# A change to a kernel

A Trainium2 kernel in Tile. Each change is traced through the code before it is run; then its result is given, and at the end why.

## The inputs

From the reference program:

~~~python
D_MODEL = 2048
BATCH = 1
SEQ = 256
DEPTH = 1
DEC_BATCH = 1
DEC_SEQ = 512
PAST_LEN = 128
H_A = 8
DK_A = 128
DV_A = 128
W_A = H_A * DV_A
CONV_DIM = 2 * H_A * DK_A + H_A * DV_A
KCONV = 5
CHUNK = 64
H_B = 8
Q_LORA = 1536
KV_LORA = 512
D_NOPE = 128
D_ROPE = 64
DV_B = 128
W_B = H_B * DV_B
Q_BLOCK = 128
ROPE_THETA = 10000.0
EPS = 1e-6
IN_SPLITS = (CONV_DIM, W_A, H_A, H_A, H_A, H_A, Q_LORA, KV_LORA, D_ROPE, W_B, D_MODEL, D_MODEL)
N_IN = sum(IN_SPLITS)
kernel_name = 'hybrid_gdn_mla_gated_encoder'
_drawn_inputs = setup_inputs
def setup_inputs(seed: int = 0) -> dict:
    key = jax.random.key(seed)
    ks = jax.random.split(key, 24)
    nrm = lambda k, shape, fan: jax.random.normal(k, shape, jnp.float32) * (fan ** -0.5)
    gain = lambda k, shape: 1.0 + 0.02 * jax.random.normal(k, shape, jnp.float32)
    def dt_bias(k):
        dt = jnp.exp(jax.random.uniform(k, (DEPTH, H_A), jnp.float32) * (math.log(0.1) - math.log(0.001)) + math.log(0.001))
        return dt + jnp.log(-jnp.expm1(-dt))
    def a_log(k):
        return jnp.log(jax.random.uniform(k, (DEPTH, H_A), jnp.float32, 1.0, 16.0))
    return {
        'x_prompt': jax.random.normal(ks[0], (BATCH, SEQ, D_MODEL), jnp.float32),
        'x_sample': jax.random.normal(ks[1], (DEC_BATCH, DEC_SEQ, D_MODEL), jnp.float32),
        'norm_in': gain(ks[2], (DEPTH, D_MODEL)),
        'w_in': nrm(ks[3], (DEPTH, D_MODEL, N_IN), D_MODEL),
        'conv_w': nrm(ks[4], (DEPTH, KCONV, CONV_DIM), KCONV),
        'a_log_f': a_log(ks[5]),
        'dt_bias_f': dt_bias(ks[6]),
        'a_log_b': a_log(ks[7]),
        'dt_bias_b': dt_bias(ks[8]),
        'o_norm_a': gain(ks[9], (DEPTH, DV_A)),
        'q_a_norm': gain(ks[10], (DEPTH, Q_LORA)),
        'w_q_b': nrm(ks[11], (DEPTH, Q_LORA, H_B * (D_NOPE + D_ROPE)), Q_LORA),
        'kv_a_norm': gain(ks[12], (DEPTH, KV_LORA)),
        'w_kv_b': nrm(ks[13], (DEPTH, KV_LORA, H_B * (D_NOPE + DV_B)), KV_LORA),
        'w_pa': nrm(ks[14], (DEPTH, W_A, D_MODEL), W_A),
        'w_pb': nrm(ks[15], (DEPTH, W_B, D_MODEL), W_B),
        'w_out': nrm(ks[16], (DEPTH, D_MODEL, D_MODEL), D_MODEL),
        'norm_f': gain(ks[17], (D_MODEL,)),
    }
def setup_inputs(seed=0):
    import zlib
    import numpy as np
    out = dict(_drawn_inputs(seed))
    spreads = {}
    factors = {'norm_in': 5.514, 'o_norm_a': 28.193, 'q_a_norm': 8.0, 'kv_a_norm': 8.0, 'norm_f': 7.974}
    for name, (base, spread) in spreads.items():
        noise = np.random.default_rng([zlib.crc32(name.encode()), seed]).standard_normal(out[name].shape)
        drawn = base * np.exp(spread * noise) if base else spread * noise
        out[name] = __import__('jax').numpy.asarray(drawn.astype(out[name].dtype))
    for name, factor in factors.items():
        out[name] = (out[name] * factor).astype(out[name].dtype)
    return out
~~~

## The kernel

This version passes the check below. Parts that the changes do not touch are left out, as marked.

~~~python
from contextlib import ExitStack
import numpy as np
import concourse.bass as bass
import concourse.tile as tile
from concourse import mybir
F32 = mybir.dt.float32
F32R = mybir.dt.float32r
AF = mybir.ActivationFunctionType
ALU = mybir.AluOpType
AX = mybir.AxisListType
PSUM = bass.MemoryType.PSUM
DRAM = bass.MemoryType.DRAM
P = 128
T = 768
NS = 512
D = 2048
KT = D // P
H = 8
NCH = T // P
SEQS = ((0, 1, 2, 3), (4, 5))
EPS = 1e-6
HALVES = ((0, 512), (512, 256))
HT = T // 2
CW = 512
WAIT = 3000.0
STEP = 2700.0
PACE = 51000.0
PAUSE = 1000.0
HASTE = 1200.0
LAST = 8
OTHERS = range(78, 87)
FIRST = 6
def order():
    conv, lat = list(range(0, 24, 2)), list(range(32, 48, 2))
    silu, rest = [24, 26, 28, 30, 48, 50, 52, 54], list(range(56, OTHERS[0], 2))
    out, between = lat[:FIRST], lat[FIRST:] + silu + rest
    for c in conv:
        out += [c, between.pop(0)]
    out += between
    return out[:-1] + [87] + out[-1:]
PAIRS = order()
class Layer:
    def __init__(self, tc, a):
        self.tc, self.nc, self.a = tc, tc.nc, a
        self.es = ExitStack()
        self.lo_turn = self.turn = 0
        self.clock = 0.0
        self.tasks = []
        self.count = 0
        self.last_pe = self.floor = None
        self.heads_on = False
        self.nosync = mybir.DependencyInfo(mybir.DependencyClass.NoSync, mybir.DependencyReason.DATA)
    def pin(self, ins, cost):
        self.last_pe = ins.ins.name
        self.clock += cost
    def here_on(self, ins):
        self.tc.add_manual_dep(ins.ins, self.last_pe, self.nosync, reason="order")
    def after_floor(self, ins):
        if self.floor is not None:
            self.tc.add_manual_dep(ins.ins, self.floor, self.nosync, reason="order")
    def mm(self, out, lhsT, rhs, start, stop, **kw):
        ins = self.nc.tensor.matmul(out, lhsT, rhs, start=start, stop=stop, **kw)
        n, m = rhs.free_size(), lhsT.free_size()
        self.pin(ins, 2.5 + (max(n, 2 * m) if rhs.dtype == F32R else 4 * max(n, m)) / 2.4)
    def tr(self, out, in_, identity):
        self.pin(self.nc.tensor.transpose(out, in_, identity), 110)
    def spawn(self, gen, wait=0.0):
        self.count += 1
        self.tasks.append((self.clock + wait, self.count, gen))
    def step_tasks(self, force=False):
        if not self.tasks:
            return False
        t = min(self.tasks, key=lambda x: x[:2])
        if t[0] > self.clock:
            if not force:
                return False
            self.clock = t[0]
        self.tasks.remove(t)
        try:
            w = next(t[2])
            self.tasks.append((self.clock + w, t[1], t[2]))
        except StopIteration:
            pass
        return True
    def run(self, main):
        for want in main:
            while self.step_tasks():
                pass
            if want is not None:
                while not want():
                    assert self.step_tasks(True)
    def pool(self, name, bufs=1, space=None, es=None, side=None):
        kw = {k: v for k, v in (("space", space), ("side", side)) if v is not None}
        if space is None:
            kw["reuse_waits"] = "tile"
        return (es or self.es).enter_context(self.tc.tile_pool(name=name, bufs=bufs, **kw))
    def apsum(self):
        self.turn = (self.turn + 1) % 4
        return self.aux[self.turn // 3 if len(self.aux) > 1 else 0].tile([P, 512], F32, name="aps", tag="a")
    def evt(self):
        return self.ev.tile([P, T], F32, name="evt", tag="ev", bufs=3)
    def setup(self):
# ... lines 103 to 105 left out
        cols = c.tile([P, a["cols"].shape[1]], F32, name="cols")
        nc.sync.dma_start(cols, a["cols"])
        self.gin, self.gq, self.gkv, self.ona = cols[:, 0:16], cols[:, 16:28], cols[:, 28:32], cols[:, 32:33]
        self.convw = cols[:, 33:153].rearrange("p (t k) -> p t k", k=5)
        self.nf = cols[:, 153:169]
        self.eps = c.tile([P, 1], F32, name="eps")
        nc.vector.memset(self.eps, EPS)
        self.oa_d = self.dram.tile([H, P, T], F32, name="oa_d")
        self.sgb_d = self.dram.tile([H, P, T], F32, name="sgb_d")
        self.sma_d = self.dram.tile([16, P, T], F32, name="sma_d")
        self.smb_d = self.dram.tile([16, P, T], F32, name="smb_d")
        self.lat_d = self.dram.tile([16, P, T], F32, name="lat_d")
        self.qkv_d = self.dram.tile([24, P, T], F32, name="qkv_d")
        self.gates_d = self.dram.tile([96, T], F32, name="gates_d")
        self.sga_d = self.dram.tile([H, P, T], F32, name="sga_d")
    def setup2(self):
        nc, a = self.nc, self.a
        c = self.gc = self.pool("gc", es=self.les)
        msk = c.tile([P, 5, P], F32, name="msk")
        nc.sync.dma_start(msk, a["consts"][:, 1:])
        self.mUI, self.mLI, self.SL, self.SU, self.ones = (msk[:, i, :] for i in range(5))
        self.minc = (self.mUI, self.mLI)
        mr = c.tile([P, 2, P], F32R, name="mr")
        nc.vector.tensor_copy(mr, msk[:, 2:4, :])
        self.mstrict = (mr[:, 0, :], mr[:, 1, :])
        self.dt = c.tile([P, 2, 16], F32, name="dt")
        nc.sync.dma_start(self.dt, a["dt"].partition_broadcast(P))
    def work_pools(self):
        self.les = ExitStack()
        self.ev = self.pool("ev")
        self.pes = ExitStack()
        self.main = self.pool("main", 2, PSUM, self.pes)
        self.aux = [self.pool("aux", 3, PSUM, self.pes)]
        self.yes = ExitStack()
        self.yp = self.pool("yp", 1, PSUM, self.yes)
    SEVEN = ((0, 1, "A11"), (0, 3, "A12"), (1, 2, "S2"), (1, 1, "S3"), (1, 0, "S1"), (1, 3, "A22"), (0, 2, "S4"))
    def weights7(self, src):
        nc = self.nc
        raw = self.wp.tile([P, CW], F32, name="wraw", tag="wraw", bufs=3)
        nc.sync.dma_start(raw, src)
        raw = raw.rearrange("p (b c) -> p b c", b=4)
        hi, lo = (self.wp.tile([P, CW], F32R, name=n, tag=n, bufs=3).rearrange("p (b c) -> p b c", b=4) for n in ("whi", "wlo"))
        nc.scalar.copy(hi[:, 1:], raw[:, 1:])
        thi, tlo = (self.wq.tile([P, 4, P], F32R, name=n, bufs=2) for n in ("Thi", "Tlo"))
# ... lines 150 to 157 left out
        self.tc.add_manual_dep(last.ins, first.ins.name, self.nosync, reason="order")
        return (hi, lo), (thi, tlo)
    def seven(self, done, ahead):
        nc = self.nc
        n = len(self.sx)
        ps = [self.seven_ps.tile([P, 512], F32, name=f"P{i}")[:, :HT] for i in range(7)]
        for j in range(n):
            ahead()
            yield lambda: self.sx[j] is not None
            w = self.w7.pop(0)
            for p, (g, b, x) in zip(ps, self.SEVEN):
                hi, lo = w[g]
                xh, xl = self.sx[j][x]
                for i, (wt, xt) in enumerate(((hi, xh), (lo, xh), (hi, xl))):
                    self.mm(p, wt[:, b], xt, start=(j == 0 and i == 0), stop=(j == n - 1 and i == 2))
                    yield
            if j in self.after:
                self.after[j]()
        f = [self.feature() for _ in range(2)]
        f11, f21, f12, f22 = f[0][:, :HT], f[0][:, HT:T], f[1][:, :HT], f[1][:, HT:T]
        add = lambda out, a, b, op=ALU.add: nc.vector.tensor_tensor(out, a, b, op=op)
        s15 = self.pair()
        s1, s5 = s15[:, 0], s15[:, 1]
        nc.scalar.copy(s1, ps[0])
        self.floor = add(f11, ps[1], s1).ins.name
        add(f12, ps[2], s1, ALU.subtract)
        add(f22, ps[3], f12)
        nc.scalar.copy(s5, ps[4])
        add(f21, ps[5], f22, ALU.subtract)
        add(f12, ps[6], f12)
        both = f[1][:, :T].rearrange("p (b c) -> p b c", b=2)
        add(both, both, s5.unsqueeze(1).broadcast_to([P, 2, HT]))
        def finish():
            yield 4000
            for i in range(2):
                yield from done[i](f[i])
                yield 1000
        self.spawn(finish())
    def ordinary(self, done, ahead):
        nc = self.nc
        n = KT // 2
        ps = [self.seven_ps.tile([P, 512], F32, name=f"P{i}")[:, :HT] for i in range(4)]
        for j in range(n):
            ahead()
            w = [t.rearrange("p (b c) -> p b c", b=4) for t in self.w7.pop(0)]
            A, B, S = self.sxt[j]
            for k, parts in enumerate(((A, [t[:, 3] for t in S]), tuple([t[:, i] for t in B] for i in range(2)))):
                for t, x in enumerate(parts):
                    for f, b in enumerate(((1, 0), (3, 2))[k]):
                        for i, (l, r) in enumerate(((0, 0), (1, 0), (0, 1))):
                            self.mm(ps[2 * f + t], w[l][:, b], x[r], start=(j == k == i == 0), stop=(j == n - 1 and k == 1 and i == 2))
                        yield
        for i in range(2):
            f = self.sp.tile([P, T], F32, name="xb", bufs=2)
            nc.scalar.copy(f[:, :HT], ps[2 * i])
            nc.vector.tensor_copy(f[:, HT:], ps[2 * i + 1])
            done[i](f)
    def combos(self, sp):
        nc, a = self.nc, self.a
        n = KT // 2
        for j in range(n):
            xa, xb = (sp.tile([P, T], F32, name=s, bufs=2) for s in ("xa", "xb"))
            ga, gb = self.gin[:, j:j + 1], self.gin[:, j + n:j + n + 1]
            nc.sync.dma_start(xa, a["xT"][j])
            nc.sync.dma_start(xb, a["xT"][j + n])
            St = sp.tile([P, 2, HT], F32, name="St", bufs=2)
            a11, a21, a12, a22 = xa[:, :HT], xa[:, HT:], xb[:, :HT], xb[:, HT:]
            A, B, Sj = self.sxt[j]
            stt = lambda o, x, g, y, op: nc.vector.scalar_tensor_tensor(o, x, g, y, op0=ALU.mult, op1=op)
            self.halves(A[0], A[1], a11, ga)
            self.halves(Sj[0][:, 3], Sj[1][:, 3], a21, ga)
            nc.scalar.activation(xb, xb, AF.Copy, scale=gb)
            self.halves(B[0], B[1], xb.rearrange("p (b c) -> p b c", b=2))
            stt(St[:, 0], a21, ga, a22, ALU.subtract)
            stt(St[:, 1], a11, ga, St[:, 0], ALU.subtract)
            self.halves(Sj[0][:, :2], Sj[1][:, :2], St, eng=nc.gpsimd)
            nc.vector.tensor_tensor(a12, a12, St[:, 1], op=ALU.subtract)
            self.halves(Sj[0][:, 2], Sj[1][:, 2], a12)
            yield
        for j in range(n):
            xa = sp.tile([P, T], F32, name="xa", bufs=2)
            nc.sync.dma_start(xa, a["xT"][j])
            nc.gpsimd.tensor_tensor(xa[:, HT:], xa[:, HT:], xa[:, :HT], op=ALU.subtract)
            hi, lo = (t[:, 3] for t in self.sxt[j][2])
            self.halves(hi, lo, xa[:, HT:], self.gin[:, j:j + 1])
            yield
    def first_squares(self):
        for i in range(2):
            f = self.feature()[:, :T]
            self.nc.sync.dma_start(f, self.lat_d[i])
            yield 4000
            if i:
                self.nc.scalar.activation(f, f, AF.Square)
                self.nc.gpsimd.tensor_tensor(self.acc, self.acc, f, op=ALU.add)
            else:
                self.nc.scalar.activation(self.acc, f, AF.Square)
    def sums(self):
        nc, a = self.nc, self.a
        r2 = self.tq.tile([P, NCH, 4], F32, name="rcol2")
        for n in range(NCH):
            for i in range(4):
                xt = self.tq.tile([P, 512], F32, name="xtok", bufs=2)
# ... lines 260 to 263 left out
        nc.vector.reduce_sum(r, r2, axis=AX.X)
        nc.scalar.activation(r, r, AF.Sqrt, bias=self.eps, scale=1.0 / D)
        nc.vector.reciprocal(r, r)
        yield 24000
        for c0, m in ((0, 4), (4, 2)):
            bp = self.aux1.tile([P, 512], F32, name="bp")
# ... lines 270 to 276 left out
        self.pad = cv.tile([P, 776], F32, name="pad")
        nc.gpsimd.memset(self.pad, 0.0)
    def phase0(self, pairs):
        nc, a = self.nc, self.a
        n = KT // 2
        self.wp = self.pool("wp")
        self.xa = self.pool("xa", es=self.xes, side="right")
        es = ExitStack()
        sp = self.pool("sx", es=es, side="right")
        two = lambda pool, sh, name: tuple(pool.tile(sh, F32R, name=name + x) for x in "hl")
        A = [two(self.xa, [P, HT], f"A{j}") for j in range(n)]
        B = [two(self.xa, [P, 2, HT], f"B{j}") for j in range(n)]
        S = {j: two(self.xa if j < 2 else sp, [P, 4, HT], f"S{j}") for j in list(range(2)) + list(reversed(range(2, n)))}
        self.sxt = [(A[j], B[j], S[j]) for j in range(n)]
        self.sx = []
        for j in range(n):
            d = {"A11": A[j], "A12": tuple(t[:, 0] for t in B[j]), "A22": tuple(t[:, 1] for t in B[j])}
            d.update({s: tuple(t[:, i] for t in S[j]) for i, s in enumerate(("S1", "S2", "S4", "S3"))})
            self.sx.append(d)
        self.wq = self.pool("wq", es=es)
        self.scratch = lambda: self.wq.tile([P, 4, P], F32, name="T", bufs=2)
        self.seven_ps = self.pool("p7", 1, PSUM, es)
        self.aux1 = self.pool("aux1", 1, PSUM, es)
        self.w7 = []
        steps = iter([(i, j) for i, _ in pairs for j in range(n)])
        def prepare():
            for i, j in [next(steps, (None, None))]:
                if i is not None:
                    self.w7.append((self.weights7 if i else self.weights)(a["w_in7"][i][:, j * CW:(j + 1) * CW]))
        prepare()
        ses = ExitStack()
        self.sp = self.pool("sp", es=ses)
        combos = self.combos(self.sp)
        for k in range(2):
            next(combos)
            if k == 0:
                prepare()
        def ahead():
            prepare()
            if next(combos, 1) is not None:
                self.startup_done()
        def opened():
            self.startup_done = lambda: None
            ses.close()
            self.rstd = self.const.tile([P, T], F32, name="rstd")
            self.rcol = self.const.tile([P, NCH], F32, name="rcol")
            self.ident = self.const.tile([P, P], F32, name="ident")
            nc.sync.dma_start(self.ident, a["consts"][:, 0, :])
            self.sq = self.pool("sq", es=es)
            self.pair = lambda: self.sq.tile([P, 2, HT], F32, name="s15")
            self.feature = lambda: self.sq.tile([P, 776], F32, name="f", bufs=3)
            self.acc = self.sq.tile([P, T], F32, name="acc")
            self.vcol, self.qcol = (self.const.tile([P, NCH], F32, name=n) for n in ("vcol", "qcol"))
            self.one = self.const.tile([P, 1], F32, name="one")
            nc.gpsimd.memset(self.one, 1.0)
            self.rooted = False
            self.tes, self.ses = ExitStack(), es
# ... lines 334 to 337 left out
        self.after = {}
        for i, done in pairs:
# ... lines 340 to 342 left out
            yield from (self.seven if i else self.ordinary)(done, ahead)
# ... lines 344 to 349 left out
        for k in range(KT):
            j = k % n
            t1, t2 = (A[j], self.C[j]) if k < n else tuple(tuple(t[:, i] for t in B[j]) for i in range(2))
            self.xs.append([(0, HT) + t1, (512, HT) + t2])
    def rest_of_x(self, k0, S):
        for k in (k0, k0 + 1):
            raw = self.pad[:, 388 * (k % 2):388 * (k % 2) + HT]
            self.nc.sync.dma_start(raw, self.a["xT"][k][:, HT:])
            hi, lo = (t[:, k % 4] for t in S[k // 4])
            self.halves(hi, lo, raw, self.gin[:, k:k + 1])
            self.C.append((hi, lo))
    def first_weights(self):
        a = self.a
        srcs = [a["w_in"][i] for i in range(len(OTHERS))]
        for name in ("w_kn", "w_v", "w_qr", "w_qn", "w_pa"):
            srcs += [a[name][i] for i in range(a[name].shape[0])]
        self.sources = iter([src[:, c:c + CW] for src in srcs for c in range(0, src.shape[1], CW)])
        self.ready = []
        for _ in range(2):
            self.make()
    def make(self):
        for src in [next(self.sources, None)]:
            if src is not None:
                self.ready.append(self.weights(src, True))
    def take(self, live=1):
        if not self.ready:
            self.make()
        out = self.ready.pop(0)
        for _ in range(3 - live - len(self.ready)):
            self.make()
        return out
    def weights(self, src, here=False):
        nc = self.nc
        raw = self.wp.tile([P, CW], F32, name="wraw", tag="wraw", bufs=3)
        nc.sync.dma_start(raw, src)
        hi = self.wp.tile([P, CW], F32R, name="whi", tag="whi", bufs=3)
        lo = self.wp.tile([P, CW], F32R, name="wlo", tag="wlo", bufs=3)
# ... lines 387 to 389 left out
        eng = nc.gpsimd if self.lo_turn % 3 or self.heads_on else nc.vector
        self.lo_turn += 1
        eng.tensor_tensor(lo, raw, hi.bitcast(F32), op=ALU.subtract)
        return hi, lo
    def project(self, nkt, xs):
        ps = self.main.tile([P, 1024], F32, name="ps", tag="ps")
        per = CW // P
        for c0 in range(0, nkt, per):
            hi, lo = self.take()
            for k in range(c0, c0 + per):
                w = slice((k - c0) * P, (k - c0 + 1) * P)
                for i in range(3):
                    for o, n, xh, xl in xs[k]:
                        self.mm(ps[:, o:o + n], (hi, hi, lo)[i][:, w], (xh, xl, xh)[i], start=(k == 0 and i == 0), stop=(k == nkt - 1 and i == 2))
                    yield
        return ps
    def scaled(self, out, ps):
        m = out.shape[0]
        two = lambda t: t.rearrange("p (b c) -> p b c", b=2)
        self.nc.vector.tensor_tensor(two(out), two(ps)[:m, :, :HT], two(self.rstd)[:m], op=ALU.mult)
    def halves(self, dst_h, dst_l, src, g=None, eng=None):
        nc = self.nc
        if g is None:
            nc.scalar.copy(dst_h, src)
            (eng or nc.vector).tensor_tensor(dst_l, src, dst_h.bitcast(F32), op=ALU.subtract)
        else:
            nc.scalar.activation(dst_h, src, AF.Copy, scale=g)
            nc.vector.scalar_tensor_tensor(dst_l, src, g, dst_h.bitcast(F32), op0=ALU.mult, op1=ALU.subtract)
    def three(self, ps, lhs, rhs, ls, rs, start, stop):
        for i, (l, r) in enumerate(((0, 0), (0, 1), (1, 0))):
            self.mm(ps, lhs[l][ls], rhs[r][rs], start=(start and i == 0), stop=(stop and i == 2))
    def parts(self, t):
        return [(o, n, t[0][:, o:o + n], t[1][:, o:o + n]) for o, n in HALVES]
    def rows(self, col, out):
        for c0, m in ((0, 4), (4, 2)):
            ps = self.apsum()
            for n in range(c0, c0 + m):
                self.mm(ps[:, (n - c0) * P:(n - c0 + 1) * P], col[:, n:n + 1].broadcast_to([P, P]), self.ident, start=True, stop=True)
            self.nc.vector.tensor_copy(out[:, c0 * P:(c0 + m) * P], ps[:, :m * P])
    def latent_norm(self, ps, acc, n, col):
        nc, r = self.nc, self.rcol
        for c in range(NCH):
            self.mm(ps[:, c:c + 1], acc[:, c * P:(c + 1) * P], self.one, start=True, stop=True)
        nc.vector.tensor_tensor(col, ps[:, :NCH], r, op=ALU.mult)
        nc.vector.tensor_tensor(col, col, r, op=ALU.mult)
        nc.scalar.activation(col, col, AF.Sqrt, bias=self.eps, scale=1.0 / n)
        nc.vector.reciprocal(col, col)
        nc.vector.tensor_tensor(col, col, r, op=ALU.mult)
    def gates(self):
# ... lines 439 to 442 left out
        self.krope = self.dram.tile([64, T], F32, name="krope")
# ... lines 444 to 449 left out
        e, u, d, r, av = (gt.tile([P, NCH, 16], F32, name="gate" + n) for n in ("e", "u", "d", "r", "a"))
        gcol = c.tile([P, NCH, 16], F32, name="gcol")
        self.bcol = c.tile([P, NCH, 16], F32, name="bcol")
# ... lines 453 to 456 left out
        nc.scalar.activation(e, e, AF.Exp, scale=-1.0)
# ... lines 458 to 467 left out
        self.ghi = c.tile([P, NCH, 16], F32R, name="ghi")
        self.glo = c.tile([P, NCH, 16], F32R, name="glo")
# ... lines 470 to 477 left out
        ex = c.tile([P, 6, NCH, 8], F32, name="ex")
        both = nc.scalar.preload_act_table_set("natural_log_exp_and_others")
        self.here_on(both)
        self.tc.add_manual_dep(both.ins, ln.ins.name, self.nosync, reason="order")
        self.tables = both.ins.name
        self.tc.add_manual_dep(nc.scalar.activation(ex, cv, AF.Exp).ins, both.ins.name, self.nosync, reason="order")
        self.eg, self.dec, self.tot = ex[:, 0:2], ex[:, 2:4], ex[:, 4:6]
    def conv(self, ct, f):
        nc, pad, w = self.nc, self.pad, self.convw
        for t, n in ((0, NS), (NS, T - NS)):
            c = t + 2 + 4 * (t >= NS)
            nc.vector.tensor_tensor(pad[:, c:c + n], f[:, t:t + n], self.rstd[:, t:t + n], op=ALU.mult)
        yield 2000
        acc = f[:, :772]
        nc.vector.tensor_scalar(acc, pad[:, 0:772], w[:, ct, 0:1], None, op0=ALU.mult)
        for k in range(1, 5):
            yield 1500
            nc.vector.scalar_tensor_tensor(acc, pad[:, k:k + 772], w[:, ct, k:k + 1], acc, op0=ALU.mult, op1=ALU.add)
        nc.scalar.activation(acc, acc, AF.Silu)
        nc.sync.dma_start(self.qkv_d[ct][:, 0:NS], f[:, 0:NS])
        nc.sync.dma_start(self.qkv_d[ct][:, NS:T], f[:, NS + 4:T + 4])
    def gdn_setup(self):
        nc, gp = self.nc, self.gp
        self.X = [[gp.tile([P, NCH, P], F32, name=f"X{i}{d}") for d in range(2)] for i in range(2)]
        self.W = [gp.tile([P, NCH, 64], F32, name=f"W{d}") for d in range(2)]
        for t in self.X[0] + self.W + self.X[1]:
            nc.vector.memset(t, 0.0)
        self.V = gp.tile([P, 32, 32], F32, name="V")
        self.eye = gp.tile([P, 16, 32], F32, name="eye")
        nc.sync.dma_start(self.eye, self.a["eye_rows"])
    def gdn(self):
# ... lines 509 to 512 left out
        for h, s in enumerate(heads):
            while h > 1 and not heads[h - 2].get("chained"):
                yield 500
            kq = s["kq"] = gp.tile([P, 2, T], F32, name="kq", bufs=2)
# ... lines 517 to 526 left out
    def gdn_ahead(self):
        for h, s in enumerate(self.heads):
            while h > 2 and not self.heads[h - 3].get("done"):
                yield 500
            yield from self.gdn_decays(s)
    def gdn_inverse(self, s):
        gp = self.gp
        R = yield from self.gdn_blocks(s)
        while s["h"] > 1 and not s["prev"]["prev"].get("chained"):
            yield 300
        self.gdn_place(s, R)
        s["placed"] = True
        s["q1s"] = gp.tile([P, NCH, 32], F32, name="q1s")
        s["q2s"] = gp.tile([P, NCH, 64], F32, name="q2s")
        yield 3500
        for d in range(2):
            self.spawn(self.gdn_merge(s, d), d * 1000)
    def tposed(self, src):
        out = []
        for c0, n in ((0, 4), (4, 2)):
            ps = self.apsum()
            for i in range(n):
                self.tr(ps[:, i * P:(i + 1) * P], src[:, (c0 + i) * P:(c0 + i + 1) * P], self.ident)
            out.append((c0, n, ps[:, :n * P].rearrange("p (n c) -> p n c", c=P)))
        return out
    def gdn_decays(self, s):
        nc, gp, h = self.nc, self.gp, s["h"]
        E = s["E"] = gp.tile([P, 2, NCH, P], F32, name="E", bufs=3)
        for d in range(2):
            mask = self.minc[d].unsqueeze(1).broadcast_to([P, 3, P])
            for g0 in (0, 3):
                parts = []
                for src in (self.ghi, self.glo):
                    rh = gp.tile([P, 3, P], F32R, name="rh", tag="rh", bufs=3)
# ... lines 561 to 571 left out
    def gdn_front(self, s):
        nc, gp, h, kq = self.nc, self.gp, s["h"], s["kq"]
        small = lambda name, sh: gp.tile([P] + sh, F32, name=name, bufs=2)
        kT = kq[:, 0, :]
        ss = s["ss"] = small("ss", [2, NCH])
        ktok = s["ktok"] = gp.tile([P, NCH, P], F32, name="ktok", bufs=2)
# ... lines 578 to 590 left out
        E = s["E"]
        while h and s["prev"]["merged"] < 2:
            yield 500
        U = s["U"] = gp.tile([P, 2, NCH, P], F32, name="U")
        for n0 in range(0, NCH, 2):
# ... lines 596 to 602 left out
            qk = gp.tile([P, 3, P], F32, name="qk", tag="rh", bufs=3)[:, 0:2]
# ... lines 604 to 607 left out
    def gdn_values(self, s):
        nc, gp = self.nc, self.gp
        small = lambda name, sh: gp.tile([P] + sh, F32, name=name, bufs=2)
# ... lines 611 to 620 left out
        vT = gp.tile([P, T], F32, name="vT")
# ... lines 622 to 625 left out
        vs = s["vs"] = gp.tile([P, NCH, P], F32, name="vs")
# ... lines 627 to 629 left out
    def gdn_blocks(self, s):
        nc, gp = self.nc, self.gp
        U, V = s["U"], self.V
        Y = self.yp.tile([P, 16, 32], F32, name="Y")
        nc.scalar.copy(Y, self.eye)
        PK = gp.tile([P, 32, 32], F32, name="PK")
# ... lines 636 to 644 left out
        spare = gp.tile([P, 2, 16, 32], F32, name="spare", tag="PK")
# ... lines 646 to 658 left out
    def gdn_place(self, s, R):
        nc, X, W = self.nc, self.X[s["h"] % 2], self.W
        cols = [R[:, :, 0:24].rearrange("p a (g d n) -> p d n a g", g=2, d=2)[:, d] for d in range(2)]
        for b in range(4):
            r = slice(32 * b, 32 * b + 32)
            o = 32 * (b % 2)
            dst = [X[1][r, :, r]] + [W[0][r, :, o:o + 32]] * (b < 3)
            for d, t in zip((1, 0), dst):
                self.here_on(nc.scalar.copy(t.rearrange("p n (a g) -> p n a g", g=2), cols[d][r]))
            dst = [X[0][r, :, r]] + [W[1][r, :, o:o + 32]] * (b > 0)
            for d, t in zip((0, 1), dst):
                nc.vector.transpose(t, cols[d][r])
    def gdn_merge(self, s, d):
# ... lines 672 to 677 left out
        for p in range(2):
            A, B = src(p), dst(p)
            for n in range(NCH):
                self.mm(q1[B, 32 * n:32 * n + 32], U[A, n, B], W[A, n, wc], start=True, stop=True, tile_position=(A.start, B.start))
        for p in range(2):
            B = dst(p)
# ... lines 684 to 686 left out
        for p in range(2):
            A, B = src(p), dst(p)
# ... lines 689 to 692 left out
        for p in range(2):
            A, B = src(p), dst(p)
# ... lines 695 to 698 left out
        A, B = slice(64 * d, 64 * d + 64), slice(64 * (1 - d), 64 * (1 - d) + 64)
# ... lines 700 to 714 left out
    def gdn_chain(self, s, q, d):
        nc, gp, h, o = self.nc, self.gp, s["h"], s["E"][:, d]
        chunks = SEQS[q] if d == 0 else SEQS[q][::-1]
        S = None
        for step, n in enumerate(chunks):
# ... lines 720 to 723 left out
            else:
# ... lines 725 to 727 left out
                r = gp.tile([P, P], F32, name=f"r{q}{d}", tag=f"r{q}{d}")
                nc.vector.scalar_tensor_tensor(r, p1[:, 0:P], self.eg[:, d, n, h:h + 1], s["vs"][:, n, :], op0=ALU.mult, op1=ALU.subtract)
                t = gp.tile([P, P], F32, name=f"t{q}{d}", tag=f"t{q}{d}")
# ... lines 731 to 734 left out
            vn = gp.tile([P, P], F32, name=f"vn{q}{d}", tag=f"r{q}{d}")
            nc.scalar.mul(vn, p2[:, 0:P], s["cc" if first else "ncc"][:, d, n:n + 1])
            if not last:
                kd = gp.tile([P, P], F32, name=f"kd{q}{d}", tag=f"t1{d}" if q else f"kd0{d}")
# ... lines 739 to 744 left out
            if not last:
                new = gp.tile([P, P], F32, name=f"S{q}{d}", bufs=2 - q)
# ... lines 747 to 750 left out
                S = new
# ... lines 752 to 760 left out
    def inverse_root(self, y, x, t):
        nc = self.nc
        nc.scalar.activation(y, x, AF.Ln)
        nc.scalar.activation(y, y, AF.Exp, scale=-0.5)
        nc.gpsimd.tensor_tensor(t, y, y, op=ALU.mult)
        nc.gpsimd.tensor_tensor(t, t, x, op=ALU.mult)
        nc.gpsimd.tensor_scalar(t, t, -0.5, 1.5, op0=ALU.mult, op1=ALU.add)
        nc.gpsimd.tensor_tensor(y, y, t, op=ALU.mult)
    def gdn_end(self, s):
        nc, gp = self.nc, self.gp
        o = [s["E"][:, d] for d in range(2)]
        nc.vector.tensor_tensor(o[0], o[0], o[1], op=ALU.add)
        rq = gp.tile([P, NCH], F32, name="rqs", bufs=2)
        nc.vector.tensor_scalar(rq, s["rq"], float(P) ** -0.5, None, op0=ALU.mult)
        so = gp.tile([P, NCH], F32, name="so", bufs=2)
        junk = gp.tile([P, P], F32, name="junk", tag="t00")
        for n in range(NCH):
            nc.scalar.activation(junk, o[0][:, n, :], AF.Square, scale=rq[:, n:n + 1], accum_out=so[:, n:n + 1])
        f = gp.tile([P, NCH], F32, name="f", bufs=2)
        nc.gpsimd.tensor_scalar(so, so, 1.0 / P, EPS, op0=ALU.mult, op1=ALU.add)
        self.inverse_root(f, so, junk[:, :NCH])
        nc.vector.tensor_tensor(f, f, rq, op=ALU.mult)
        nc.vector.tensor_tensor(o[0], o[0], f.unsqueeze(2).broadcast_to([P, NCH, P]), op=ALU.mult)
        sga = gp.tile([P, T], F32, name="sga", tag="vT")
# ... lines 785 to 791 left out
    def done(self, t):
# ... lines 793 to 795 left out
        def plain(f):
# ... lines 797 to 806 left out
            else:
                nc.scalar.activation(f, f, AF.Square)
                nc.gpsimd.tensor_tensor(acc, acc, f, op=ALU.add)
            if t in (43, 47):
                yield 12000
                while not self.rooted:
                    yield 1000
                ps = self.aux1.tile([P, 512], F32, name="bp")
# ... lines 815 to 818 left out
        if t - PAIRS[0] in (0, 1):
            return lambda f: nc.sync.dma_start(dst[t - first], f)
        return (lambda f: self.conv(t, f)) if dst is None else plain
    def latents(self, ids, gain, place):
        nc = self.nc
        raws = []
        for i in list(ids) + [None]:
            if i is not None:
                t = self.evt()
                nc.sync.dma_start(t, self.lat_d[i])
                raws.append((i, t))
            if i is None or len(raws) > 1:
                i, t = raws.pop(0)
                hi, lo = place(i)
                self.halves(hi, lo, t, gain[:, i - ids[0]:i - ids[0] + 1])
                self.lat[i] = (hi, lo)
            yield 5000 if i < 12 else 0
    def park(self, i):
        return self.lp.tile([P, T], F32R, name=f"L{i}", tag=f"L{i}")
    def phase1(self):
# ... lines 839 to 841 left out
        self.heads = []
        yield from self.phase0([(i, (self.done(t), self.done(t + 1))) for i, t in enumerate(PAIRS)])
        self.ges = ExitStack()
        self.gt = self.pool("gt", es=self.ges)
        def gdn():
            yield from self.gates()
            self.ges.close()
            self.gp = self.pool("gp", es=self.ges)
            self.gdn_setup()
            self.heads_on = True
            yield from self.gdn()
        self.spawn(gdn())
        for i, t in enumerate(OTHERS):
            ps = yield from self.project(KT, self.xs)
            f = self.evt()
            self.scaled(f, ps)
            nc.sync.dma_start(self.smb_d[t - 72], f)
        self.xes.close()
    def rotary(self, src):
        nc = self.nc
        sw = self.evt()
        for b in range(0, P, 64):
            nc.sync.dma_start(sw[b:b + 32], src[b + 32:b + 64])
            nc.sync.dma_start(sw[b + 32:b + 64], src[b:b + 32])
        nc.gpsimd.tensor_tensor(sw, sw, self.sin, op=ALU.mult)
        nc.vector.tensor_tensor(src, src, self.cos, op=ALU.mult)
        nc.vector.tensor_tensor(src, src, sw, op=ALU.add)
    def phase2(self):
# ... lines 870 to 875 left out
        drams = lambda name, n, sh: [self.dram.tile(sh, F32, name=f"{name}{i}") for i in range(n)]
        self.kn_d, self.qn_d = drams("kn_d", H, [P, T]), drams("qn_d", H, [P, T])
        self.v_d, self.qr_d = drams("v_d", H, [P, NCH, P]), drams("qr_d", 4, [P, T])
        self.kr_d = self.dram.tile([P, T], F32, name="kr_d")
        def kv():
            yield from self.latents(range(12, 16), self.gkv, lambda i: (self.park(2 * i - 24), self.park(2 * i - 23)))
            self.rows(self.vcol, self.rstd)
            self.kvn = True
        def q():
            yield from self.latents(range(12), self.gq, lambda i: tuple(cp.tile([P, T], F32R, name=f"c{x}{i}") for x in "hl"))
            while not self.kdone:
                yield 500
            self.rows(self.qcol, self.rstd)
            self.qn = True
# ... lines 890 to 893 left out
        def out(ps, row, dst):
            t = self.evt()
            nc.vector.tensor_tensor(t, ps[:, :T], row, op=ALU.mult)
            nc.sync.dma_start(dst, t)
# ... lines 898 to 903 left out
        for j in range(4):
            acc = [self.main.tile([P, 1024], F32, name="ps", tag="ps"), self.apsum()]
# ... lines 906 to 951 left out
    def load(self, to, i, src, place, name):
        raw = self.evt()
        self.nc.sync.dma_start(raw, src)
        if place is None:
            t = tuple(self.ap.tile([P, T], F32R, name=name + x) for x in "hl")
        else:
            t = (self.park(place), self.park(place + 1))
        self.halves(t[0], t[1], raw, eng=self.nc.gpsimd)
        to[i] = t
    def early(self):
        self.ob_d = self.dram.tile([H, P, T], F32, name="ob_d")
        self.q, self.k, self.qpe = {}, {}, {}
        for to, i, src, place, name in ((self.k, -1, self.kr_d, 0, "kpe"), (self.q, 0, self.qn_d[0], 2, "qn"),
                                        (self.k, 0, self.kn_d[0], 4, "kn")):
            self.load(to, i, src, place, name)
            yield 4000
        self.load_rotary(0)
    def load_rotary(self, h):
        nc, raw, q = self.nc, self.evt(), self.park(6 + h % 2)
        for i in range(2):
            nc.sync.dma_start(raw[64 * i:64 * i + 64], self.qr_d[h // 2][64 * (h % 2):64 * (h % 2) + 64])
        nc.scalar.copy(q, raw)
        nc.gpsimd.tensor_tensor(q[64:], raw[64:], q[64:].bitcast(F32), op=ALU.subtract)
        self.qpe[h] = q
    def attention(self):
# ... lines 977 to 981 left out
        def loads(h):
            self.load(q, h, self.qn_d[h], 2 if h % 2 == 0 else None, "qn")
            yield 3000
            self.load(k, h, self.kn_d[h], 4 if h % 2 == 0 else None, "kn")
            yield 3000
            self.load_rotary(h)
        def two(name, sh, bufs):
            return tuple(ap.tile(sh, F32R, name=name + x, bufs=bufs) for x in "hl")
        units = [(h, t0, n, b0) for h in range(H) for t0, n, b0 in ((0, 512, 0), (0, 512, 2), (512, 256, 0))]
        full = slice(0, P)
        def scores(u):
# ... lines 993 to 995 left out
            for i in range(2):
# ... lines 997 to 1001 left out
                m = ap.tile([P, 1], F32, name="m", bufs=4)
                nc.vector.reduce_max(m, s, axis=AX.X)
                nc.vector.tensor_scalar(m, m, -sc, None, op0=ALU.mult)
                pr = ap.tile([P, 512], F32, name="pr", bufs=6)
                z = ap.tile([P, 1], F32, name="z", bufs=4)
# ... lines 1007 to 1014 left out
        def transposes(u):
            h, t0, n, b0 = u["u"]
            u["p"] = two("pt", [P, 4, 256], 2)
            for i, pr in enumerate(u["pr"]):
                pt = self.apsum()
                for c in range(n // P):
                    self.tr(pt[:, c * P:(c + 1) * P], pr[:, c * P:(c + 1) * P], self.ident)
                hi, lo = (t[:, :n // P, i * P:(i + 1) * P] for t in u["p"])
                self.halves(hi, lo, pt[:, :n].rearrange("p (c q) -> p c q", q=P))
                yield PAUSE
        def product(u):
            h, t0, n, b0 = u["u"]
            po = self.apsum()
            for c in range(n // P):
                for i, (l, r) in enumerate(((0, 0), (0, 1), (1, 0))):
                    self.mm(po[:, :256], v[h][l][:, t0 // P + c, :], u["p"][r][:, c, :], start=(c == 0 and i == 0), stop=(c == n // P - 1 and i == 2))
            w = slice(t0 + b0 * P, t0 + b0 * P + 256)
            nc.vector.tensor_tensor(ob[h][:, w], po[:, :256], ob[h][:, w], op=ALU.mult)
            if t0:
                nc.sync.dma_start(self.ob_d[h], ob.pop(h))
            yield PAUSE
        us = [dict(u=u) for u in units]
        for t in range(len(us) + 3):
            if t < len(us):
# ... lines 1039 to 1041 left out
                if t % 3 == 1:
                    raw = ap.tile([P, NCH, P], F32, name="rawv")
# ... lines 1044 to 1046 left out
                    ob[h] = ap.tile([P, T], F32, name="ob", bufs=2)
# ... lines 1048 to 1058 left out
    def load_halves(self, src, es, name, side=None):
        pool = self.pool(name, es=es, side=side)
        out = []
        for h in range(H):
            raw = self.evt()
            self.nc.sync.dma_start(raw, src[h])
            hi = pool.tile([P, T], F32R, name=f"{name}h{h}")
            lo = pool.tile([P, T], F32R, name=f"{name}l{h}")
            self.halves(hi, lo, raw)
            out.append(self.parts((hi, lo)))
        return out
    def phase3(self):
        nc, a = self.nc, self.a
        pa_d = self.dram.tile([16, P, T], F32, name="pa_d")
# ... lines 1073 to 1077 left out
        for f in range(16):
            g = tp.tile([P, T], F32, name="g", bufs=2)
# ... lines 1080 to 1083 left out
            if f == LAST:
# ... lines 1085 to 1088 left out
                def heads():
                    yield 6000
                    for h, t in enumerate(ob):
                        raw = [tp2.tile([P, T], F32, name=n, bufs=2) for n in ("g", "pa")]
                        for i in range(2):
                            self.here_on(nc.sync.dma_start(raw[i], self.ob_d[h + 4 * i]))
                        yield 1000
                        yield from self.combine(raw, *t)
                        hx[h] = self.places(*t)
                self.spawn(heads())
                self.scratch = lambda: tp2.tile([P, 4, P], F32, name="T", bufs=2)
# ... lines 1100 to 1108 left out
        self.pair = lambda: tp2.tile([P, 2, HT], F32, name="s15")
        self.after = {}
# ... lines 1111 to 1113 left out
        m_d = self.dram.tile([8, P, HT], F32, name="m_d")
        def mixed(j, i, g):
            def done(f):
                x = raws[j][i]
                if 72 + j + 8 * i in OTHERS:
# ... lines 1119 to 1130 left out
        def here(j):
            h = j - 2
            lo = [mx.tile([P, T], F32R, name=f"mX{i}{j}", tag=f"R{i}{j - 1}") for i in range(2)]
            if j < 2:
                hi = [mx.tile([P, T], F32R, name=f"mH{i}{j}") for i in range(2)]
            else:
                hi = [op.tile([P, T], F32R, name=f"mH{i}{j}", tag=f"X{i}{h}" if h < 4 else f"H{i}{h - 4}") for i in range(2)]
            m[j] = lo, hi, (mx if j < 2 else op if h < 4 else np_).tile([P, 2, 3, HT], F32R, name=f"mS{j}", tag=f"S{h}")
            yield from self.combine(raws[j], *m[j])
            sx[j] = self.places(*m[j])
        for j in range(8):
            raws.append([mx.tile([P, T], F32, name=f"R{i}{j}") if j < 7 else op.tile([P, T], F32, name=f"R{i}7", tag=f"H{i}2") for i in range(2)])
            tiles = [tp2.tile([P, T], F32, name=n, bufs=2) for n in ("g", "pa")]
            loads = iter(zip(tiles, (self.smb_d[j], self.smb_d[j + 8])))
            def ahead(n=iter(range(4))):
                prepare()
                for _ in range((1, 1, 0, 0)[next(n)]):
                    nc.sync.dma_start(*next(loads))
# ... lines 1149 to 1159 left out
        self.scratch = lambda: op.tile([P, 4, P], F32, name="T", tag=f"H{next(turn) % 2}3")
        self.after = {h: (lambda p=p: self.spawn(here(p))) for h, p in ((0, 5), (2, 6), (4, 7))}
        self.spawn(here(4))
        y_d = self.dram.tile([14, P, T], F32, name="y_d")
        acc = self.rstd
        self.pair = lambda: np_.tile([P, 2, HT], F32, name="s15")
        def added(f, xs):
            def done(t):
                x = xs[f % 2]
                nc.vector.tensor_tensor(t, t, x, op=ALU.add)
                if f == 0:
                    nc.scalar.activation(acc, t, AF.Square)
                else:
                    nc.scalar.activation(x, t, AF.Square)
                    nc.gpsimd.tensor_tensor(acc, acc, x, op=ALU.add)
                nc.scalar.activation(t, t, AF.Copy, scale=self.nf[:, f:f + 1])
                nc.sync.dma_start(y_d[f], t)
                return
                yield
            return done
        ws, yT = {}, []
        def last_weights(c, hi, lo):
            raw = self.wp.tile([P, CW], F32, name="wraw", tag="wraw", bufs=3)
            nc.sync.dma_start(raw, a["w_out"][:, c * CW:(c + 1) * CW])
            self.halves(hi, lo, raw)
            ws[c] = hi, lo
        def freed(j):
            if j < 2:
                old = mx.tile([P, 4, CW], F32R, name=f"old{j}", tag=f"S{j - 2}")
                for i in range(2):
                    last_weights(2 * j + i, old[:, 2 * i], old[:, 2 * i + 1])
            else:
                old_y(op, j, 3)
        def old_y(pool, j, n):
            t = pool.tile([P, n, T], F32, name=f"yT{j}", tag=f"S{j - 2}")
            f = 3 * (j - 2)
            nc.sync.dma_start(t, y_d[f:f + n].rearrange("f p t -> p f t"))
            yT.append((f, n, t))
        def last_steps():
            for c in range(4, 6):
                ws[c] = self.weights(a["w_out"][:, c * CW:(c + 1) * CW])
            freed(5)
        for j in range(7):
            xs = []
            def ahead(n=iter(range(8))):
                prepare()
                for i in [next(n) - 6]:
                    if i >= 0:
                        xs.append(op.tile([P, T], F32, name=f"x{i}", tag=f"H{i}2"))
                        nc.sync.dma_start(xs[i], a["xT"][2 * j + i])
# ... lines 1210 to 1216 left out
        for c in range(6, 8):
            last_weights(c, *(self.wq.tile([P, CW], F32R, name=n, bufs=2) for n in ("Thi", "Tlo")))
# ... lines 1219 to 1222 left out
        yp = np_.tile([P, 9, 2 * P], F32, name="yp", tag="S5")
        out = self.pool("out", 8, PSUM)
        bank = lambda: out.tile([P, 512], F32, name="ops", tag="o")
# ... lines 1226 to 1228 left out
        def rest_of_m():
            rs = []
            for j in range(10):
                if j < 8:
                    raw = self.evt()[:, :HT]
                    nc.sync.dma_start(raw, m_d[j])
                    rs.append(raw)
                if j > 1:
                    self.halves(m[j - 2][1][0][:, HT:], m[j - 2][0][0][:, HT:], rs[j - 2])
                yield 1400
        self.spawn(rest_of_m())
        full = slice(0, P)
        halves = [(m[k % 8][1][k // 8], m[k % 8][0][k // 8]) for k in range(KT)]
# ... lines 1242 to 1277 left out
    def preparer(self, steps):
        steps = iter(steps)
        def prepare():
            for src, i in [next(steps, (None, 0))]:
                if src is not None:
                    self.w7.append(self.weights7(src[:, i * CW:(i + 1) * CW]))
        return prepare
    def operands(self, pool, j):
        X, Hi = ([pool.tile([P, T], F32R, name=f"{n}{i}{j}") for i in range(2)] for n in "XH")
        return X, Hi, pool.tile([P, 2, 3, HT], F32R, name=f"S{j}")
    def places(self, X, Hi, S):
        two = lambda i, o: (Hi[i][:, o:o + HT], X[i][:, o:o + HT])
        d = {"A11": two(0, 0), "S3": two(0, HT), "A12": two(1, 0), "A22": two(1, HT)}
        d.update({n: (S[:, 0, i], S[:, 1, i]) for i, n in enumerate(("S1", "S2", "S4"))})
        return d
    def combine(self, raw, X, Hi, S):
        nc = self.nc
        xa, xb = raw
        t = self.evt().rearrange("p (b c) -> p b c", b=2)
        a11, a21, a12, a22 = xa[:, :HT], xa[:, HT:], xb[:, :HT], xb[:, HT:]
# ... lines 1298 to 1314 left out
    def whole(self):
        yield from self.phase1()
        yield from self.phase2()
        yield from self.phase3()
    def emit(self):
        with self.es:
            self.setup()
            self.run(self.whole())
            assert not self.tasks
def tiles(w, m):
    k, n = w.shape
    return np.ascontiguousarray(w.reshape(k // P, P, n // m, m).transpose(2, 1, 0, 3).reshape(n // m, P, (k // P) * m))
def cols(v):
    return np.ascontiguousarray(v.reshape(-1, P).T)
def sevens(wt, pairs):
    n = wt.shape[2] // (2 * P)
    q = wt.reshape(-1, P, 2, n, P)
    q = np.stack([q[list(p)] for p in pairs])
    return np.ascontiguousarray(np.stack([q[:, 1, :, 0], q[:, 0, :, 0], q[:, 1, :, 1], q[:, 0, :, 1]], axis=3)).reshape(len(pairs), P, n * 512)
# ... lines 1334 to 1370 left out
def kernel(**inputs):
# ... lines 1372 to 1376 left out
    for name, v in arrays.items():
        a[name] = nc.dram_tensor("in_" + name, v.shape, mybir.dt.from_np(v.dtype), kind="ExternalInput").ap()
    a["y"] = nc.dram_tensor("out_y", (T, 2 * P), F32, kind="ExternalOutput").ap()
    a["yT"] = nc.dram_tensor("out_yT", (14, P, T), F32, kind="ExternalOutput").ap()
# ... lines 1381 to 1387 left out
~~~

## The check

Each version is built for the chip and then run in the instruction-level simulator with its race detector on. The run must end, and the outputs must be finite and agree with the reference within bounds. A version can fail by a data race, a semaphore race, a deadlock, NaN or inf, wrong values, a read of memory that it has not written, or a refusal by the build. The simulator fills memory that was never written with NaN and refuses most reads of bytes that still belong to an earlier tile. Tile gives a tile its slot at its first write; tiles of one tag take their slots in the order in which the code first writes them, while other ready work may be reordered; a deadlock over slots is found when the kernel is built.

## Change 1, to the kernel above

~~~diff
--- before.py
+++ after.py
@@ -215,34 +215,42 @@
     def combos(self, sp):
         nc, a = self.nc, self.a
         n = KT // 2
+        two = lambda t: t.rearrange("p (b c) -> p b c", b=2)
+        gains = lambda j: (self.gin[:, j:j + 1], self.gin[:, j + n:j + n + 1])
+        def loaded(j, m=2):
+            t = [sp.tile([P, T], F32, name=s, bufs=2) for s in ("xa", "xb")[:m]]
+            for i in range(m):
+                nc.sync.dma_start(t[i], a["xT"][j + i * n])
+            return t
         for j in range(n):
-            xa, xb = (sp.tile([P, T], F32, name=s, bufs=2) for s in ("xa", "xb"))
-            ga, gb = self.gin[:, j:j + 1], self.gin[:, j + n:j + n + 1]
-            nc.sync.dma_start(xa, a["xT"][j])
-            nc.sync.dma_start(xb, a["xT"][j + n])
-            St = sp.tile([P, 2, HT], F32, name="St", bufs=2)
-            a11, a21, a12, a22 = xa[:, :HT], xa[:, HT:], xb[:, :HT], xb[:, HT:]
+            xa, xb = loaded(j)
+            ga, gb = gains(j)
             A, B, Sj = self.sxt[j]
-            stt = lambda o, x, g, y, op: nc.vector.scalar_tensor_tensor(o, x, g, y, op0=ALU.mult, op1=op)
-            self.halves(A[0], A[1], a11, ga)
-            self.halves(Sj[0][:, 3], Sj[1][:, 3], a21, ga)
-            nc.scalar.activation(xb, xb, AF.Copy, scale=gb)
-            self.halves(B[0], B[1], xb.rearrange("p (b c) -> p b c", b=2))
-            stt(St[:, 0], a21, ga, a22, ALU.subtract)
-            stt(St[:, 1], a11, ga, St[:, 0], ALU.subtract)
-            self.halves(Sj[0][:, :2], Sj[1][:, :2], St, eng=nc.gpsimd)
-            nc.vector.tensor_tensor(a12, a12, St[:, 1], op=ALU.subtract)
-            self.halves(Sj[0][:, 2], Sj[1][:, 2], a12)
+            self.halves(A[0], A[1], xa[:, :HT], ga)
+            self.halves(Sj[0][:, 3], Sj[1][:, 3], xa[:, HT:], ga)
+            self.halves(B[0], B[1], two(xb), gb)
             yield
         for j in range(n):
-            xa = sp.tile([P, T], F32, name="xa", bufs=2)
-            nc.sync.dma_start(xa, a["xT"][j])
+            xa, xb = loaded(j)
+            ga, gb = gains(j)
+            Sj = self.sxt[j][2]
+            St = sp.tile([P, 2, HT], F32, name="St", bufs=2)
+            stt = lambda o, x, g, y, op: nc.vector.scalar_tensor_tensor(o, x, g, y, op0=ALU.mult, op1=op)
+            nc.scalar.activation(xb, xb, AF.Copy, scale=gb)
+            stt(St[:, 0], xa[:, HT:], ga, xb[:, HT:], ALU.subtract)
+            stt(St[:, 1], xa[:, :HT], ga, St[:, 0], ALU.subtract)
+            nc.vector.tensor_tensor(xb[:, :HT], xb[:, :HT], St[:, 1], op=ALU.subtract)
+            self.halves(Sj[0][:, :2], Sj[1][:, :2], St)
+            self.halves(Sj[0][:, 2], Sj[1][:, 2], xb[:, :HT])
+            yield
+        for j in range(n):
+            xa, = loaded(j, 1)
             nc.gpsimd.tensor_tensor(xa[:, HT:], xa[:, HT:], xa[:, :HT], op=ALU.subtract)
             hi, lo = (t[:, 3] for t in self.sxt[j][2])
             self.halves(hi, lo, xa[:, HT:], self.gin[:, j:j + 1])
             yield
     def first_squares(self):
-        for i in range(2):
+        for i in range(4):
             f = self.feature()[:, :T]
             self.nc.sync.dma_start(f, self.lat_d[i])
             yield 4000
@@ -302,7 +310,7 @@
         def prepare():
             for i, j in [next(steps, (None, None))]:
                 if i is not None:
-                    self.w7.append((self.weights7 if i else self.weights)(a["w_in7"][i][:, j * CW:(j + 1) * CW]))
+                    self.w7.append((self.weights7 if i > 1 else self.weights)(a["w_in7"][i][:, j * CW:(j + 1) * CW]))
         prepare()
         ses = ExitStack()
         self.sp = self.pool("sp", es=ses)
@@ -340,7 +348,7 @@
             if i == pairs[-1][0]:
                 self.after = {j: (lambda j=j: self.rest_of_x(2 * j - 4, S)) for j in range(2, 6)}
                 self.after[6] = lambda: self.first_weights()
-            yield from (self.seven if i else self.ordinary)(done, ahead)
+            yield from (self.seven if i > 1 else self.ordinary)(done, ahead)
         while self.tasks:
             self.step_tasks(True)
         es.close()
@@ -387,7 +395,7 @@
         copy = nc.scalar.copy(hi, raw)
         if here:
             self.here_on(copy)
-        eng = nc.gpsimd if self.lo_turn % 3 or self.heads_on else nc.vector
+        eng = nc.gpsimd if self.lo_turn > 15 and (self.lo_turn % 3 or self.heads_on) else nc.vector
         self.lo_turn += 1
         eng.tensor_tensor(lo, raw, hi.bitcast(F32), op=ALU.subtract)
         return hi, lo
@@ -816,7 +824,7 @@
                 yield 3000
         if t == 88:
             return lambda f: iter([1000 * bool(nc.sync.dma_start(self.gates_d, f[:96, :T]))])
-        if t - PAIRS[0] in (0, 1):
+        if t - PAIRS[0] in range(4):
             return lambda f: nc.sync.dma_start(dst[t - first], f)
         return (lambda f: self.conv(t, f)) if dst is None else plain
     def latents(self, ids, gain, place):
~~~

### Trace

1. The diff, in order.
   - `combos` goes from two stages of 8 yields to three. It touches the `sp` tags `xa`, `xb`, `St` (2 slots each) and `A`, `B`, `S` of `sxt`. The `lo` half of `Sj[:, :2]` moves from gpsimd to vector.
   - `first_squares` runs 4 trips, over `lat_d[0..3]`, `acc` and tag `f` (3 slots).
   - `prepare` uses `weights` for i = 0 and 1, `weights7` from i = 2.
   - The pair loop uses `ordinary` for i = 0 and 1, in PSUM tags `P0`..`P3`.
   - `weights` puts the first 16 `lo` subtractions on vector.
   - `done` returns the bare DMA for `t - PAIRS[0]` in 0..3.

2. Who is pair 1? `lat` is 32, 34, ..., 46 and `FIRST` is 6, so `PAIRS` begins 32, 34, 36, 38, 40, 42, 0. Pair 0 is tiles 32 and 33, pair 1 is 34 and 35. `range(4)` covers exactly these. `ordinary` calls `done[i](f)` without iterating, so it needs a plain callable that issues at once, and the lambda with `dma_start` is one. The definition of `first` is not printed; `first_squares` already reads tile 32 back as `lat_d[0]`, so tiles 34 and 35 land in `lat_d[2]` and `lat_d[3]`, which the new trips read.

3. Do the stages of `combos` meet their readers? Two yields run in `phase0`, then one per `ahead()`.
   - Pair 0, trip j: yields 1..j+3 are done. Stage 1 of j is yield j+1, so `A`, `B` and `S[:, 3]` are written before the matmuls. At j=0 yields 1..3 are out, at j=5 stage 1 is complete, at j=7 yield 10 is out.
   - Pair 1, trip j: yields to 11+j. It reads only `A`, `B` and `S[:, 3]`.
   - Stage 3 of j is yield 17+j, and it overwrites `S[:, 3]`. Yield 17 comes at pair 1, j=6, yield 18 at j=7. They overwrite `S0` and `S1`, whose ordinary reads were coded at j=0 and j=1.
   - Pair 2, trip j: yields to 19+j. Stage 2 of j is yield 9+j, stage 3 is 17+j, both coded earlier. At j=5 yield 24 is out; at j=6 `next(combos, 1)` gives 1 and `startup_done` runs.
   The overwrite follows the last ordinary read of each `S` in code, and Tile orders that write after the read.

4. Is the arithmetic preserved? Stage 1 for `B` now passes raw `two(xb)` with `gb`: `halves` makes hi = round(x·g) and lo = x·g − hi, the same product as before. Stage 2 scales `xb` whole by `gb` before any read, so `St0 = a21·ga − a22`, `St1 = a11·ga − St0`, and the third operand is `a12 − St1`. These match the removed lines. Moving the `a12` subtraction before the first `halves` changes nothing, as that call reads only `St`. Stage 3 gives `(a21 − a11)·ga`. All values agree with what `seven` expects under S1, S2, S4, S3.

5. Are the new operands legal? `self.gin` columns are [128, 1] float32 scalars, used the same way by `A`. `B[0].bitcast(F32)` has shape [P, 2, 384], equal to `two(xb)`. All are SBUF tiles starting at partition 0, so no VectorE quadrant mismatch occurs. `xa, = loaded(j, 1)` unpacks a list of one. Tags come from the given names, so `xa` and `xb` keep their slots.

6. Can the `xb` slots cycle? At the end of pair 0, `ordinary` takes two `xb` tiles, after the tiles of yields 9 and 10. Those have all their readers coded inside their own yield: the activation, the `St` lines and the last `halves`. Next, yield 11 needs an `xb` slot held by an output tile, freed by its PSUM copy and its DMA. Those depend on pair 0's matmuls, never on yield 11. At the end of pair 1, yields 17 and 18 use only `xa`. `sp` closes at pair 2, j=6, after every user has been coded.

7. Are weights consumed in the form prepared? `steps` hands out (i, j) in pair order, and both selectors use `i > 1`. Entries 0..15 are (hi, lo) pairs for `ordinary`; entry 16 on is the nested form for `seven`. `sevens` packs every pair alike: blocks are f1/k0, f0/k0, f1/k1, f0/k1. `ordinary` takes (1, 0) for the first K half and (3, 2) for the second, so f=0 gets blocks 1 and 3. This holds for pair 1 too. Two or three `whi` entries are live, within 3 slots. `lo_turn` runs 0..15 for these sixteen, on vector, legal.

8. PSUM for two ordinary pairs: `P0`..`P3` take one bank each. Pair 1's first matmul per bank has `start=True` at j=k=i=0, and waits for pair 0's copies, as the tags have one slot. The Trainium skill's PSUM page states that such a first matmul clears the bank's written bits and overwrites; no other group shares the bank. Closed.

9. Is `acc` complete? Tile 32 sets it and tiles 33, 34, 35 add; `plain` no longer handles 34 and 35. A `seven` trip is 21 matmuls of 2.5 + 384/2.4 = 162.5 ns, about 3.4 us. `opened` runs at j=6, so pair 2 ends about 6.8 us later and its `finish` first acts near 10.8 us. If `first_squares` is spawned there (line unseen), its initial square comes near 4 us, before any add; its others near 8, 12 and 16 us. Pair 5's norm comes far later.

10. Could tag `f` stick? First writes go square 0, square 1, pair 2's two tiles, square 2, square 3. Each square's readers are coded before the next square's tile, and pair 2's tiles are freed by readers that need no later square. Three slots suffice.

11. Does the later `opened` starve `conv`? `conv` reads `self.rstd` and `self.pad`, both made under `sums`, without a guard; tile 43 does poll `self.rooted`. The first conv pair is index 6. From `opened` to its `finish` was about 6.8 + 5·27.3 + 4 = 147 us and is now about 6.8 + 4·27.3 + 4 = 120 us. `sums` has 24 chunks whose pauses are unprinted, plus `yield 24000`. Under about 3.5 us per chunk it ends in time. The printed lines do not settle this; no failure follows from them.

12. Weighing: the riskiest new access is stage 3's overwrite of `S[:, 3]` while a second ordinary pair reads it; yield 17 falling at pair 1, j=6 closes it. The remaining doubt is the 27 us cut from the slack before `conv`, which would surface as a build-time failure or an unwritten read. The forecast is a pass.

Verdict before the run: it passes the check (chance of passing: 77 in 100).

### Result

The version passed the check. It also gave the right result on a Trainium2 chip.

## Why change 1 passed

A near version was refused by the build:

~~~text
ValueError: Not enough space for pool "sp" with 21 kb per partition, max_allocated=0 in MemoryType.SB. There was 20.5 kb per partition left
  Pool allocated at kernel.py:96
  line 1389, in kernel: Layer(tc, a).emit()
  line 1327, in emit: with self.es:
~~~

From that version to this one:

~~~diff
--- before.py
+++ after.py
@@ -235,11 +235,12 @@
             ga, gb = gains(j)
             Sj = self.sxt[j][2]
-            St = sp.tile([P, 3, HT], F32, name="St", bufs=2)
+            St = sp.tile([P, 2, HT], F32, name="St", bufs=2)
             stt = lambda o, x, g, y, op: nc.vector.scalar_tensor_tensor(o, x, g, y, op0=ALU.mult, op1=op)
             nc.scalar.activation(xb, xb, AF.Copy, scale=gb)
             stt(St[:, 0], xa[:, HT:], ga, xb[:, HT:], ALU.subtract)
             stt(St[:, 1], xa[:, :HT], ga, St[:, 0], ALU.subtract)
-            nc.vector.tensor_tensor(St[:, 2], xb[:, :HT], St[:, 1], op=ALU.subtract)
-            self.halves(Sj[0][:, :3], Sj[1][:, :3], St)
+            nc.vector.tensor_tensor(xb[:, :HT], xb[:, :HT], St[:, 1], op=ALU.subtract)
+            self.halves(Sj[0][:, :2], Sj[1][:, :2], St)
+            self.halves(Sj[0][:, 2], Sj[1][:, 2], xb[:, :HT])
             yield
         for j in range(n):
~~~

`sp` is opened in `phase0` beside `xa`, `sx` and `wq`, so its three tags must fit in what is left. In the passing version `xa` and `xb` each take 2 × 768 × 4 = 6144 bytes, and `St = sp.tile([P, 2, HT], F32, name="St", bufs=2)` takes 2 × 2 × 384 × 4 = 6144. The total is 18432 bytes, 18 KiB.

The near version's `[P, 3, HT]` makes `St` 9216 bytes and the pool 21504, exactly the message's 21 kb against 20.5 kb left. It is 0.5 kb too large. The rule is from the message: a pool must fit the remaining bytes per partition. The added line `nc.vector.tensor_tensor(xb[:, :HT], xb[:, :HT], St[:, 1], op=ALU.subtract)` puts the third operand into the dead half of `xb`, so no third row is needed.

The order also holds. Stage 3 first overwrites `S[:, 3]` at yield 17, which is pair 1, j=6, while ordinary pair 1 reads `S0` at j=0. The bare-DMA return for `range(4)` matches `ordinary`, which calls `done[i](f)` without iterating.

The trace in hindsight. The forecast was right. Steps 3, 4 and 7 decided it: 2 yields in `phase0` plus one per `ahead()` put yield 17 at pair 1, j=6 and the exhausted call at pair 2, j=6, and both selectors use `i > 1`. Those counts recompute.

Step 11 is false in part: "both made under `sums`". The tile `self.rstd = self.const.tile([P, T], F32, name="rstd")` is made in `opened`; its fill is not printed. No step added up the `sp` pool, which had 2.5 kb to spare by the near version's message.

Steps 2, 9, 10 and 11 rested partly on left-out lines. The result settles the doubt about `conv` for this build.

To carry over. When a change adds a stage that needs one more intermediate, add up every tag of the pool, slots included, against the space left. Check also whether a dead half of an existing tile can hold the value.
